# A change to a kernel

A Trainium2 kernel in Tile for eight cores. Each change is traced through the code before it is run; then its result is given, and at the end why.

## The inputs

From the reference program:

~~~python
D_MODEL = 1024
BATCH = 1
SEQ = 256
DEPTH = 2
CTX_LEN = 256
GRID_W = 64
ROPE_DIM = 32
ROPE_BASE = 10000.0
DA_HEADS = 6
DA_QK = ROPE_DIM
DA_V = 2 * DA_QK
NA_HEADS = 6
NA_DIM = 64
NA_KH = 8
NA_KW = 16
MLA_HEADS = 4
MLA_Q_RANK = 256
MLA_KV_RANK = 128
MLA_NOPE = 64
MLA_ROPE = ROPE_DIM
MLA_V = 64
MIX_WIDTH = DA_HEADS * DA_V + NA_HEADS * NA_DIM + MLA_HEADS * MLA_V
SPLITS = (DA_HEADS * 2 * DA_QK, DA_HEADS * 2 * DA_QK, DA_HEADS * DA_V,
          NA_HEADS * NA_DIM, NA_HEADS * NA_DIM, NA_HEADS * NA_DIM,
          MLA_Q_RANK, MLA_KV_RANK, MLA_ROPE)
W_IN_COLS = sum(SPLITS)
SPLIT_POINTS = tuple(int(v) for v in np.cumsum(SPLITS)[:-1])
DA_SCALE = DA_QK ** -0.5
NA_SCALE = NA_DIM ** -0.5
MLA_SCALE = (MLA_NOPE + MLA_ROPE) ** -0.5
D_FF = 2816
CONV_W = 3
Q_BLOCK = 128
LN_EPS = 1e-6
NEG_INF = -1e30
DEEPNORM_ALPHA = (2 * DEPTH) ** 0.25
DEEPNORM_BETA = (8 * DEPTH) ** -0.25
kernel_name = "hybrid_diffmla_natten_convffn_dit"
~~~

The reference program's inputs, by name, type and shape, before any split over the cores:

~~~text
x: bfloat16 [1, 256, 1024]
c: bfloat16 [1, 1024]
ctx: bfloat16 [1, 256, 1024]
c_ctx: bfloat16 [1024]
w_ada: bfloat16 [2, 1024, 6144]
b_ada: bfloat16 [2, 6144]
w_in: bfloat16 [2, 1024, 2720]
lam_q1: bfloat16 [2, 32]
lam_k1: bfloat16 [2, 32]
lam_q2: bfloat16 [2, 32]
lam_k2: bfloat16 [2, 32]
diff_norm_w: bfloat16 [2, 64]
na_rpb: bfloat16 [2, 6, 15, 31]
mla_q_norm_w: bfloat16 [2, 256]
mla_kv_norm_w: bfloat16 [2, 128]
w_uq: bfloat16 [2, 256, 384]
w_ukv: bfloat16 [2, 128, 512]
w_out: bfloat16 [2, 1024, 1024]
ln1_g: bfloat16 [2, 1024]
ln1_b: bfloat16 [2, 1024]
w_up: bfloat16 [2, 1024, 5632]
conv_w: bfloat16 [2, 3, 5632]
conv_b: bfloat16 [2, 5632]
w_down: bfloat16 [2, 2816, 1024]
ln2_g: bfloat16 [2, 1024]
ln2_b: bfloat16 [2, 1024]
~~~

## The kernel

This version passes the check below. Parts that the changes do not touch are left out, as marked.

~~~python
import math
import numpy as np
import ml_dtypes
import concourse.bass as bass
from concourse import mybir
A = mybir.AluOpType
AF = mybir.ActivationFunctionType
AX = mybir.AxisListType
BF = mybir.dt.bfloat16
H = mybir.dt.float16
FR = mybir.dt.float32r
F32 = mybir.dt.float32
# ... lines 13 to 27 left out
def _consts():
    bf = ml_dtypes.bfloat16
    ident = np.eye(128)
# ... lines 31 to 73 left out
def kernel(tc, ins, outs):
# ... lines 75 to 80 left out
    pid = nc.partition_id()
# ... lines 82 to 84 left out
    V, S, G, P, SY = nc.vector, nc.scalar, nc.gpsimd, nc.tensor, nc.sync
    with tc.sbuf_pool(name="sb", bufs=1) as sb, tc.psum_pool(name="ps", bufs=8) as pp:
        cnt = [0]
        def T(shape, dt, name, **kw):
            cnt[0] += 1
            return sb.tile(shape, dt, name=f"{name}_{cnt[0]}", **kw)
        def PS(dt=F32, cols=512):
            cnt[0] += 1
            return pp.tile([128, cols], dt, name=f"ps_{cnt[0]}", tag="b")
        crow = T([16, 128], BF, "crow")
        S.dma_start(out=crow[0:8, :], in_=ins["c"][0, :].rearrange("(k p) -> k p", p=128))
        S.dma_start(out=crow[8:16, :], in_=ins["c_ctx"][:].rearrange("(k p) -> k p", p=128))
        blkt = T([128, 128], F32, "blkt")
        SY.dma_start(out=blkt[:], in_=cf_d[:, 576:704])
        blk = blkt[:]
        cb = T([128, 512], BF, "cb")
        SY.dma_start(out=cb[:], in_=cb_d[:, :])
        ident, rot, perm, ones = (cb[:, i * 128:(i + 1) * 128] for i in range(4))
        cf = T([128, 576], F32, "cf")
        xraw = {}
        for s, nm in (("c", "ctx"), ("x", "x")):
            xraw[s] = T([128, 256], BF, "xraw" + s)
            S.dma_start(out=xraw[s][:], in_=ins[nm][0].rearrange("t (j f) -> j t f", j=4))
        cos, sin, mask = cf[:, 0:256], cf[:, 256:512], cf[:, 512:576]
        wada, win, wout, wup, wdn = {}, {}, {}, {}, {}
        def load_ada(l):
            wada[l] = T([128, 8, 768], BF, "wada", tag="wada", bufs=1)
            src = ins["w_ada"][l].rearrange("(k p) c -> p k c", p=128)
            for h in range(4):
                SY.dma_start(out=wada[l][:, 2 * h:2 * h + 2, :], in_=src[:, 2 * h:2 * h + 2, :])
        load_ada(0)
        brow = T([12, 128], BF, "brow")
# ... lines 117 to 122 stand in the diff
        zc = T([32, 127], BF, "zc")
        is_b = (pid + 2) >> 3
        is_7 = (pid + 1) >> 3
        head = nc.s_assert_within(pid - is_b * 6 - is_7, 0, 5)
        pair = nc.s_assert_within(is_7, 0, 1)
        SY.dma_start(out=zc[:], in_=z_d[:, 0:127])
        for ll in range(L):
            SY.dma_start(out=rp0[0:31, ll, :], in_=ins["na_rpb"][ll, bass.ds(head, 1), :, :].rearrange("o r d -> d (o r)"))
        csown = T([128, 2, 32], F32, "csown")
        for i in range(2):
            SY.dma_start(out=csown[64:96, i, :], in_=cf_d[64:96, bass.ds(pid * 32 + i * 256, 32)])
        SY.dma_start(out=cf[:], in_=cf_d[:, 0:576])
        def load_attn(l):
            w = ins["w_in"][l]
            wml[l] = T([128, 8, 448], BF, "wml")
# ... lines 138 to 143 left out
            for k in range(2):
                SY.dma_start(out=wuq[l][:, k, :, 0:96], in_=ins["w_uq"][l, k * 128:k * 128 + 128, bass.ds(pair * 192, 192)].rearrange("p (a c) -> p a c", a=2))
            SY.dma_start(out=wukv[l][:], in_=ins["w_ukv"][l, :, bass.ds(pair * 256, 256)])
        def load_win(l):
            w = ins["w_in"][l]
            win[l] = T([128, 8, 384], BF, "win")
            for dst, seg in enumerate((0, 3, 1, 4, 2, 5)):
                SY.dma_start(out=win[l][:, :, dst * 64:dst * 64 + 64], in_=w[:, bass.ds(head * 64 + seg * 384, 64)].rearrange("(k p) c -> p k c", p=128))
        def rot_cols(l):
            src = wml[l][:, :, 384:416].rearrange("p k (x h d) -> p k x h d", h=2, d=8)
            dst = wml[l][:, :, 416:448].rearrange("p k (x h d) -> p k x h d", h=2, d=8)
            pin(G.tensor_scalar(out=dst[:, :, :, 0, :], in0=src[:, :, :, 1, :], scalar1=-1.0, scalar2=None, op0=A.mult))
            G.tensor_copy(out=dst[:, :, :, 1, :], in_=src[:, :, :, 0, :])
            for c in range(2):
                src = wuq[l][:, c, :, 64:96].rearrange("p a (x h d) -> p a x h d", h=2, d=8)
                dst = wuq[l][:, c, :, 96:128].rearrange("p a (x h d) -> p a x h d", h=2, d=8)
# ... lines 160 to 166 stand in the diff
                SY.dma_start(out=t[:], in_=ins[nm][l].rearrange("(j f) -> j f", f=256).unsqueeze(1).broadcast_to([4, 32, 256]))
                lnp[l, nm] = t
        def load_out(l):
            wout[l] = T([128, 8, 1024], BF, "wout", tag="wout", bufs=1)
            src = ins["w_out"][l]
# ... lines 172 to 181 stand in the diff
                SY.dma_start(out=wup[l][:, :, h * 352:h * 352 + 352],
                             in_=ins["w_up"][l, :, bass.ds(pid * 352 + h * 2816, 352)].rearrange("(k p) c -> p k c", p=128))
            wdn[l] = T([128, 3, 1024], BF, "wdn", tag="wdn", bufs=1)
            SY.dma_start(out=wdn[l][:, 0:2, :], in_=ins["w_down"][l, 0:256, :].rearrange("(k p) c -> p k c", p=128))
            SY.dma_start(out=wdn[l][0:96, 2, :], in_=ins["w_down"][l, 256:352, :])
        mhalf = T([128, 2], F32, "mhalf")
        G.memset(mhalf[:], -0.5)
        idh = T([128, 128], H, "idh")
        V.tensor_copy(out=idh[:], in_=ident)
        idf = T([128, 128], F32, "idf")
        V.tensor_copy(out=idf[:], in_=ident)
# ... lines 193 to 195 left out
        onr = on1[:].bitcast(FR)
# ... lines 197 to 204 left out
        V.tensor_copy(out=blkr[:], in_=blk)
        sel = T([128, 32], F32, "sel")
        V.tensor_scalar(out=sel[:], in0=blk[:, 0:32], scalar1=1024.0, scalar2=None, op0=A.mult)
# ... lines 208 to 212 left out
        V.tensor_scalar(out=nblk[:], in0=blk, scalar1=-1.0, scalar2=None, op0=A.mult)
# ... lines 214 to 219 left out
        kall = T([128, 2, 512], H, "kall")
# ... lines 221 to 225 left out
        S.activation(out=cth[:], in_=pc[:, 0:16], func=AF.Tanh, scale=0.5)
        chf = T([128, 16], F32, "chf")
        V.tensor_scalar(out=chf[:], in0=pc[:, 0:16], scalar1=0.5, scalar2=None, op0=A.mult)
        silf = T([128, 16], F32, "silf")
        V.scalar_tensor_tensor(out=silf[:], in0=cth[:], scalar=1.0, in1=chf[:], op0=A.add, op1=A.mult)
        sil = T([128, 2, 2, 8], H, "sil")
        sv = silf[:].rearrange("p (c k) -> p c k", c=2)
        V.tensor_copy(out=sil[:, :, 0, :], in_=sv)
        V.tensor_tensor(out=sil[:, :, 1, :], in0=sv, in1=sil[:, :, 0, :], op=A.subtract)
        ada, adab, adar = {}, {}, {}
        def ada_layer(l):
            pa = PS()
            m = P.matmul(pa[:, 0:24], lhsT=ident, rhs=zero[:], start=True, stop=False)
            if l:
                pin(m)
# ... lines 241 to 250 stand in the diff
                cc.wait_inc(cc.sems[0], inc, acquire=[rcv[:]])
            adar[l] = rcv
            a = T([128, 48, 2], F32, "ada")
            V.tensor_copy(out=a[:].rearrange("p g c -> p (g c)"), in_=rcv[:].rearrange("p r f -> p (r f)"))
            for v in (1, 4):
                V.tensor_scalar(out=a[:, v * 8:v * 8 + 8, :], in0=a[:, v * 8:v * 8 + 8, :], scalar1=1.0, scalar2=None, op0=A.add)
            ab = T([128, 48, 2], H, "adab")
            V.tensor_copy(out=ab[:], in_=a[:])
            ada[l], adab[l] = a, ab
        gate = {}
        def make_gate(l, v, s):
            pg = PS()
# ... lines 263 to 272 left out
        pin = tc.keep_in_program_order
        def together(*gens):
            gens = list(gens)
            while gens:
                for g in list(gens):
                    try:
                        next(g)
                    except StopIteration:
                        gens.remove(g)
# ... lines 282 to 295 left out
        def norm_T(z, mean, rstd):
            n = T([128, 256], F32, "nrm", tag="nrm", bufs=2)
            V.tensor_scalar(out=n[:], in0=z, scalar1=mean, scalar2=rstd, op0=A.subtract, op1=A.mult)
            pt = PS()
# ... lines 300 to 302 left out
        def ag(snd, stream, name):
            rcv = T([128, 8, 256], BF, name, tag="hL", bufs=2)
            with tc.collective(replica_groups=GROUPS, shared_outs=[rcv[:]], sems=1, stream=stream) as cc:
                inc = cc.remote_dma_broadcast_einops(rcv[:], snd[:], remote_sem=cc.sems[0], repeat="R p f -> S p R f")
                cc.wait_inc(cc.sems[0], inc, acquire=[rcv[:]])
            return rcv
        def agk(snd, stream, name, nk=8):
            rcv = T([128, nk, 8, 32], H, name, tag=name, bufs=3 if name == "hT" else 2)
            with tc.collective(replica_groups=GROUPS, shared_outs=[rcv[:]], sems=1, stream=stream) as cc:
                inc = cc.remote_dma_broadcast_einops(rcv[:], snd[:].rearrange("p (k t) -> p k t", t=32), remote_sem=cc.sems[0], repeat="R p k t -> S p k R t")
                cc.wait_inc(cc.sems[0], inc, acquire=[rcv[:]])
            return rcv[:].rearrange("p k r t -> p k (r t)")
        def vecs(l, v, s):
            ci = 0 if s == "x" else 1
            a = ada[l][:, v * 8:v * 8 + 8, ci]
            return a.rearrange("p (j h) -> p h j", h=2)
        def mod_send(pt, l, vsh, s, stream, lo):
            sc = vecs(l, vsh + 1, s).unsqueeze(3).broadcast_to([128, 2, 4, 32])
            sh = vecs(l, vsh, s).unsqueeze(3).broadcast_to([128, 2, 4, 32])
# ... lines 322 to 336 stand in the diff
        hsl = {}
        def latents(l, s):
            h, hl = hsl[s]
            pl = PS()
            for step in range(4):
                hx, half = (h, hl)[step // 2], step % 2
                for g in range(4):
                    i = half * 4 + g
                    m = P.matmul(pl[g * 32:g * 32 + 32, 0:448], lhsT=hx[:, i * 32:i * 32 + 32], rhs=wml[l][:, 2 * g + half, :], start=(step == 0), stop=(step == 3))
                    if step == 0 and g == 0:
                        pn(m)
            yield
            pr = T([128, 384], FR, "partr", tag="partr", bufs=1)
            S.copy(out=pr[:], in_=pl[:, 0:384])
# ... lines 351 to 385 left out
            S.copy(out=t[96:128, 6, :], in_=t[64:96, 6, :])
            V.tensor_tensor(out=t[:, 3:6, :], in0=cs[:], in1=t[:, 0:3, :], op=A.subtract)
            yield
# ... lines 389 to 393 left out
        def norm0(s):
            st = T([128, 2], F32, "st")
            scr = T([128, 256], F32, "scr", tag="pt1", bufs=3)
            V.tensor_reduce(out=st[:, 0:1], in_=xraw[s][:], op=A.add, axis=AX.X)
            V.scalar_tensor_tensor(out=scr[:], in0=xraw[s][:], scalar=1.0, in1=xraw[s][:], op0=A.mult, op1=A.mult, accum_out=st[:, 1:2])
            yield
            mean, rstd = ln_stats(st)
# ... lines 401 to 408 stand in the diff
            load_win(0)
            lamt = T([128, 4, L, 32], BF, "lamt")
            for i, nm in enumerate(("lam_q1", "lam_k1", "lam_q2", "lam_k2")):
# ... lines 412 to 419 stand in the diff
                    r0 = 7 - (2 * qt + rq)
                    G.tensor_copy(out=rp[0:31, rq, :, qt, :], in_=rp0[0:31, :, r0:r0 + 4])
            for hf in range(2):
                pb = PS()
                for c in range(32):
                    ck = hf * 32 + c
                    for rq in range(2):
                        P.matmul(pb[rq * 64:rq * 64 + 64, c * 16:c * 16 + 16], lhsT=zc[0:31, 63 - ck:127 - ck],
# ... lines 428 to 431 left out
        def prep_a2():
            for o, pb, hf in bts:
                pin(V.tensor_tensor(out=o, in0=pb[:, :].rearrange("p (c s) -> p s c", s=16),
                                in1=mask[:, hf * 32:hf * 32 + 32].unsqueeze(1).broadcast_to([128, 16, 32]), op=A.add))
# ... lines 436 to 440 left out
        def load_rest():
            gt = T([1, 8], H, "gt", tag="gt", bufs=1)
            gd = SY.dma_start(out=gt[0:1, 0:8], in_=hL["x"][0:1, 0, 0:8])
            with tc.issue_after(gd.ins):
                load_out(0)
                load_ln(0, ("ln1_g", "ln1_b"))
                load_ada(1)
                load_ffn(0)
                load_ln(0, ("ln2_g", "ln2_b"))
# ... lines 450 to 481 stand in the diff
                ps = PS()
                for n, (q, k) in enumerate(qk):
                    P.matmul(ps[:, 0:nk], lhsT=q[:, qt * 128:qt * 128 + 128], rhs=k[:, 0:nk], start=(n == 0), stop=(n == n2 and bias is None))
                if bias is not None:
                    P.matmul(ps[:, 256:512], lhsT=ident, rhs=bias[:, qt, :], start=False, stop=True)
                m = T([128, 1], F32, "m", tag="m", bufs=8)
                V.tensor_reduce(out=m[:], in_=ps[:, 0:nk], op=A.max, axis=AX.X)
                ms.append(m)
            for qt in range(2):
                if on_act:
                    S.activation(out=dm[:, qt, :], in_=ident, func=AF.Identity, scale=ms[qt][:])
                else:
                    V.tensor_scalar(out=dm[:, qt, :], in0=ident, scalar1=ms[qt][:], scalar2=None, op0=A.mult)
# ... lines 495 to 501 stand in the diff
                    kt = kb * 2 + i
                    o = ps[:, i * 256:i * 256 + 256]
                    for n, (q, k) in enumerate(qk):
                        P.matmul(o, lhsT=k[:, kt * 128:kt * 128 + 128], rhs=q[:, :], start=(n == 0), stop=False)
                    if bias is not None and kt >= 2:
                        for qt in range(2):
                            P.matmul(ps[:, i * 256 + qt * 128:i * 256 + qt * 128 + 128], lhsT=bias[:, qt, (kt - 2) * 128:(kt - 1) * 128], rhs=ident, start=False, stop=False)
                    P.matmul(o, lhsT=onr, rhs=dm[:].rearrange("p a b -> p (a b)"), start=False, stop=True)
                S.activation(out=pt[:, kb * 2:kb * 2 + 2, :].rearrange("p a b -> p (a b)"), in_=ps[:, :], func=AF.Exp, scale=u["scale"])
            u["pt"] = pt
        def values(u, po, i, vs):
            nt = u["nk"] // 128
            for qt in range(2):
                for kt in range(nt):
                    P.matmul(po[:, qt, i, 0:65], lhsT=u["pt"][:, kt, qt * 128:qt * 128 + 128], rhs=va[:, kt, vs, 0:65], start=(kt == 0), stop=(kt == nt - 1))
        def to_mix(mt, mix, scale):
            pt = PS(H)
            for qt in range(2):
                P.transpose(pt[:, qt * 128:qt * 128 + 128], mt[:, qt, :], idh[:])
            if scale is None:
# ... lines 522 to 539 stand in the diff
            h = hT[s]
            w = win[l]
            ks = 256 if s == "x" else 0
            pqk = PS()
            for on, o in ((want_q, 0), (True, 128)):
                for i, (hh, j) in enumerate(KK):
                    if on:
                        m = P.matmul(pqk[:, o * 2:o * 2 + 256], lhsT=w[:, 2 * j + hh, o:o + 128], rhs=rhs_of(h, i), start=(i == 0), stop=(i == 7))
                        if s == "c" and i == 0:
                            pin(m)
            yield
            pv = PS()
            for tt in range(2):
                for i, (hh, j) in enumerate(KK):
                    m = P.matmul(pv[:, tt * 128:tt * 128 + 128], lhsT=h[:, i, tt * 128:tt * 128 + 128],
# ... lines 555 to 560 left out
            if s == "c":
                V.tensor_copy(out=kall[:, 0, 0:256], in_=pqk[:, 256:512])
                if want_q:
                    S.copy(out=qz[s, 0][0:32, :], in_=pqk[0:32, 0:256])
                    V.tensor_copy(out=qz[s, 1][32:64, :], in_=pqk[32:64, 0:256])
                    S.activation(out=qz[s, 2][64:128, :], in_=pqk[64:128, 0:256], func=AF.Copy, scale=0.125)
            else:
                raw = T([64, 512], H, "raw", tag="raw", bufs=1)
                S.copy(out=raw[:], in_=pqk[0:64, :])
                S.activation(out=qz[s, 2][64:128, :], in_=pqk[64:128, 0:256], func=AF.Copy, scale=0.125)
                S.copy(out=kall[64:128, 0, 256:512], in_=pqk[64:128, 256:512])
                pr = PS()
                P.matmul(pr[0:64, :], lhsT=rot[0:64, 0:64], rhs=raw[:], start=True, stop=True)
                t1 = T([64, 512], F32, "t1", tag="t1", bufs=1)
                t2 = T([64, 512], F32, "t2", tag="t2", bufs=1)
                c2 = cos[0:64, :].unsqueeze(1).broadcast_to([64, 2, 256])
                s2 = sin[0:64, :].unsqueeze(1).broadcast_to([64, 2, 256])
# ... lines 578 to 599 stand in the diff
            rec = T([128, 2, 3], F32, "rec", tag="rec3", bufs=2)
            V.reciprocal(out=rec[:, :, 0:2], in_=pv[:, :, :, 64])
            V.tensor_scalar(out=rec[:, :, 1], in0=rec[:, :, 1], scalar1=nlam[:, l:l + 1], scalar2=None, op0=A.mult)
            a = T([128, 2, 2, 64], F32, "a1", tag="a1", bufs=1)
            V.tensor_tensor(out=a[:], in0=pv[:, :, :, 0:64], in1=rec[:, :, 0:2].unsqueeze(3).broadcast_to([128, 2, 2, 64]), op=A.mult)
            d = T([128, 2, 64], F32, "a2", tag="a2", bufs=1)
            V.tensor_tensor(out=d[:], in0=a[:, :, 0, :], in1=a[:, :, 1, :], op=A.add)
            sq = T([128, 2, 64], F32, "sqa", tag="sqa", bufs=1)
            ss = T([128, 2], F32, "ssa", tag="ssa", bufs=2)
            for qt in range(2):
                V.scalar_tensor_tensor(out=sq[:, qt, :], in0=d[:, qt, :], scalar=1.0 / 64.0, in1=d[:, qt, :], op0=A.mult, op1=A.mult, accum_out=ss[:, qt:qt + 1])
            rs = T([128, 2], F32, "rs", tag="rs", bufs=4)
            V.tensor_scalar(out=ss[:], in0=ss[:], scalar1=EPS, scalar2=None, op0=A.add)
            G.tensor_tensor(out=rs[:], in0=ss[:], in1=mhalf[:], op=A.pow)
            values(us[2], pw, 0, 1)
            mt = T([128, 2, 128], H, "mt", tag="mt", bufs=2)
# ... lines 616 to 621 stand in the diff
            ks = 256 if s == "x" else 0
            kt0 = ks // 128
            G.tensor_copy(out=kall[64:128, :, ks:ks + 256], in_=lat[64:128, 6:7, :].broadcast_to([64, 2, 256]))
            if want_q:
                M = 128 if s == "x" else 96
                pqh = PS()
                for a in range(2):
                    for n in range(2):
                        for c in range(2):
                            P.matmul(pqh[0:M, a * 256:a * 256 + 256], lhsT=wuq[l][:, c, a, 0:M], rhs=lat[:, c + 3 * n, :],
                                     start=(n == 0 and c == 0), stop=(n == 1 and c == 1))
            pkn = PS()
            for a in range(2):
                for n in range(2):
                    P.matmul(pkn[0:64, a * 256:a * 256 + 256], lhsT=wukv[l][:, a * 128:a * 128 + 64], rhs=lat[:, 2 + 3 * n, :], start=(n == 0), stop=(n == 1))
            pv = PS()
# ... lines 638 to 643 left out
            if want_q:
# ... lines 645 to 649 left out
                else:
                    t1 = T([128, 2, 256], F32, "t1b", tag="t1", bufs=1)
                    t2 = T([128, 2, 256], F32, "t2b", tag="t2", bufs=1)
                    qr = t1[64:96]
                for a in range(2):
                    if s == "x":
                        V.tensor_tensor(out=t1[64:96, a], in0=pq2[64:96, a], in1=cos[64:96, :], op=A.mult)
                        V.tensor_tensor(out=t2[64:96, a], in0=pq2[96:128, a], in1=sin[96:128, :], op=A.mult)
                        V.tensor_tensor(out=t1[64:96, a], in0=t1[64:96, a], in1=t2[64:96, a], op=A.add)
                    S.copy(out=q1[0:64, a], in_=pq2[0:64, a])
                    S.copy(out=q1[64:96, a], in_=qr[:, a])
                    V.tensor_tensor(out=q1[96:128, a], in0=qr[:, a], in1=q1[64:96, a], op=A.subtract)
                S.copy(out=kall[0:64, :, kk], in_=pk2)
                V.tensor_tensor(out=q2[0:64], in0=pq2[0:64], in1=q1[0:64], op=A.subtract)
                G.tensor_copy(out=q2[64:128], in_=q1[0:64])
            else:
                S.copy(out=kall[0:64, :, kk], in_=pk2)
            V.tensor_tensor(out=kal2[64:128, :, kk], in0=pk2, in1=kall[0:64, :, kk], op=A.subtract)
            G.tensor_copy(out=kal2[0:64, :, kk], in_=kall[0:64, :, kk])
            S.copy(out=va[:, kt0:kt0 + 2, :, 0:64], in_=pvv.rearrange("p a (u d) -> p a u d", u=2))
            if want_q:
                return q1, q2
# ... lines 672 to 690 stand in the diff
            yield
# ... lines 692 to 698 stand in the diff
                return
            S.activation(out=t[:], in_=xo[:], func=AF.Square, accum_out=st[:, 3:4])
            yield
            mean, rstd = ln_stats(st[:, 2:4])
            yield
            pt = norm_T(xo[:], mean, rstd)
            yield
            if nm == "ln1":
                mod_send(pt, l, 3, s, s, False)
# ... lines 708 to 718 stand in the diff
                    P.matmul(py[j * 32:j * 32 + 32, 0:256], lhsT=rcv[:, r, :], rhs=wout[l][:, r, j * 256:j * 256 + 256], start=(r == 0), stop=(r == 7))
            return py
        def ffn(l, streams, hook):
            cw, hb = cvb[l]
            hid = {s: T([128, 3, 2, 128], H, "hid", tag="hid", bufs=2) for s in streams}
            us, out_r = {}, rcv_now
            def up(s, i):
                h = hT[s]
                o, n = CH[i]
                pu = PS()
                for gv in range(2):
                    for ii, (hh, j) in enumerate(KK):
                        c = gv * 352 + o
                        m = P.matmul(pu[0:n, gv * 256:gv * 256 + 256], lhsT=wup[l][:, 2 * j + hh, c:c + n], rhs=rhs_of(h, ii), start=(ii == 0), stop=(ii == 7))
# ... lines 733 to 737 left out
            def conv(s, i):
# ... lines 739 to 752 left out
                S.activation(out=gb[0:n, :], in_=pc2[0:n, 0:256], func=AF.Identity, scale=0.5, bias=hb[0:n, 2 * i:2 * i + 1])
                V.scalar_tensor_tensor(out=gb[0:n, :], in0=th[0:n, :], scalar=1.0, in1=gb[0:n, :], op0=A.add, op1=A.mult)
                for b in range(2):
                    V.scalar_tensor_tensor(out=hid[s][0:n, i, b, :].rearrange("p (r t) -> p r t", t=16),
                                           in0=pc2[0:n, 256:512].rearrange("p (r t) -> p r t", t=32)[:, :, b * 16:b * 16 + 16],
                                           scalar=cw[0:n, 2 * i + 1, 3:4],
                                           in1=gb[0:n, :].rearrange("p (r t) -> p r t", t=32)[:, :, b * 16:b * 16 + 16], op0=A.add, op1=A.mult)
            py = {}
            def down(s, i):
                o, n = CH[i]
                for b in range(2):
                    for hf in range(2):
                        if i == 0:
                            py[s, b, hf] = PS()
                        P.matmul(py[s, b, hf][:, :], lhsT=hid[s][0:n, i, b, :], rhs=wdn[l][0:n, i, hf * 512:hf * 512 + 512], start=(i == 0), stop=(i == 2))
# ... lines 768 to 775 stand in the diff
                                                         rearrange="R (S t) (c f) -> S (t c) R f", sizes=dict(c=8, f=256, t=16))
                    cc.wait_inc(cc.sems[0], inc, acquire=[rcv[:]])
                out_r[s] = rcv
            if len(streams) == 2:
                c, x = streams
                seq = [(up, c, 0), (up, c, 1), (conv, c, 0), (up, c, 2), (conv, c, 1), (up, x, 0), (conv, c, 2), (up, x, 1), (conv, x, 0),
                       (down, c, 0), (down, c, 1), (down, c, 2), (send, c), (up, x, 2), (conv, x, 1), (hook, 0), (conv, x, 2), (hook, 1),
                       (down, x, 0), (down, x, 1), (down, x, 2), (send, x), (hook, 2)]
            else:
                (x,) = streams
                seq = [(up, x, 0), (up, x, 1), (conv, x, 0), (up, x, 2), (conv, x, 1), (conv, x, 2),
# ... lines 787 to 798 left out
        res = {s: xraw[s] for s in "xc"}
        for l in range(L):
            streams = "cx" if l == 0 else "x"
            mix = {s: T([128, 256], H, "mix") for s in streams}
# ... lines 803 to 819 left out
            if l == 0:
                load_rest()
                lprod = T([128, 2, L, 32], F32, "lprod")
                pin(V.tensor_tensor(out=lprod[:, 0], in0=lamt[:, 0], in1=lamt[:, 1], op=A.mult))
                pin(V.tensor_tensor(out=lprod[:, 1], in0=lamt[:, 2], in1=lamt[:, 3], op=A.mult))
                lsum = T([128, 2, L], F32, "lsum")
                V.tensor_reduce(out=lsum[:], in_=lprod[:], op=A.add, axis=AX.X)
                lexp = T([128, 2, L], F32, "lexp")
                S.activation(out=lexp[:], in_=lsum[:], func=AF.Exp)
                nlam = T([128, L], F32, "nlam")
                V.tensor_tensor(out=nlam[:], in0=lexp[:, 1, :], in1=lexp[:, 0, :], op=A.subtract)
                dnf = T([128, L], F32, "dnf")
                G.memset(dnf[:], 1.0)
                for ll in range(L):
# ... lines 834 to 862 stand in the diff
            for s in streams:
                make_gate(l, 5, s)
            nres = {}
            pc = {}
            def hook(i):
                PN[0] = True
                if i == 0:
                    ps = ffn_sum(rcv_now["c"])
                    pc["c"] = post(l, "ln2", ps[:, 0:256], "c", x1["c"][:], nres)
                elif i == 1:
                    next(pc["c"])
                else:
                    for _ in pc["c"]:
                        pass
            rcv = ffn(l, streams, hook)
# ... lines 878 to 897 left out
            res = nres
        fin = T([128, 256], BF, "fin")
        V.tensor_copy(out=fin[:], in_=res["x"][:])
# ... lines 901 to 903 left out
~~~

## The check

Each version is built for the chip and then run in the instruction-level simulator with its race detector on. The run must end, and the outputs must be finite and agree with the reference within bounds. A version can fail by a data race, a semaphore race, a deadlock, NaN or inf, wrong values, a read of memory that it has not written, or a refusal by the build. The simulator fills memory that was never written with NaN and refuses most reads of bytes that still belong to an earlier tile. Tile gives a tile its slot at its first write; tiles of one tag take their slots in the order in which the code first writes them, while other ready work may be reordered; a deadlock over slots is found when the kernel is built.

## Change 1, to the kernel above

~~~diff
--- before.py
+++ after.py
@@ -117,6 +117,12 @@
         S.dma_start(out=brow[:], in_=ins["b_ada"].rearrange("l (i p) -> (l i) p", p=128))
         bsel = T([12, 48], BF, "bsel")
         S.dma_start(out=bsel[:], in_=z_d[0:12, 127:175])
+        lnp, conv = {}, {}
+        def load_conv(l, eng):
+            conv[l] = T([4, 704], BF, "conv")
+            eng.dma_start(out=conv[l][0:3, :].rearrange("p (h c) -> p h c", h=2), in_=ins["conv_w"][l].rearrange("r (h c) -> r h c", h=2)[:, :, bass.ds(pid * 352, 352)])
+            eng.dma_start(out=conv[l][3:4, :].rearrange("p (h c) -> p h c", h=2), in_=ins["conv_b"][l:l + 1].rearrange("r (h c) -> r h c", h=2)[:, :, bass.ds(pid * 352, 352)])
+        load_conv(0, S)
         wuq, wukv, gcat, wml = {}, {}, {}, {}
         rp0 = T([32, L, 15], BF, "rp0")
         rp = T([32, 2, L, 2, 4], BF, "rp")
@@ -160,7 +166,6 @@
                 G.tensor_scalar(out=dst[:, :, :, 0, :], in0=src[:, :, :, 1, :], scalar1=-1.0, scalar2=None, op0=A.mult)
                 G.tensor_copy(out=dst[:, :, :, 1, :], in_=src[:, :, :, 0, :])
         load_attn(0)
-        lnp, conv = {}, {}
         def load_ln(l, nms):
             for nm in nms:
                 t = T([128, 256], BF, nm)
@@ -172,10 +177,6 @@
             SY.dma_start(out=wout[l][0:64, 0:6, :], in_=src[0:384, :].rearrange("(r p) c -> p r c", p=64))
             SY.dma_start(out=wout[l][64:128, 0:6, :], in_=src[384:768, :].rearrange("(r p) c -> p r c", p=64))
             SY.dma_start(out=wout[l][:, 6:8, :], in_=src[768:1024, :].rearrange("(r p) c -> p r c", p=128))
-        def load_conv(l):
-            conv[l] = T([4, 704], BF, "conv")
-            SY.dma_start(out=conv[l][0:3, :].rearrange("p (h c) -> p h c", h=2), in_=ins["conv_w"][l].rearrange("r (h c) -> r h c", h=2)[:, :, bass.ds(pid * 352, 352)])
-            SY.dma_start(out=conv[l][3:4, :].rearrange("p (h c) -> p h c", h=2), in_=ins["conv_b"][l:l + 1].rearrange("r (h c) -> r h c", h=2)[:, :, bass.ds(pid * 352, 352)])
         def load_ffn(l):
             wup[l] = T([128, 8, 704], BF, "wup", tag="wup", bufs=1)
             for h in range(2):
@@ -241,10 +242,15 @@
             for k in range(8):
                 for i in range(6):
                     o = pa[:, 4 * i:4 * i + 4]
-                    P.matmul(o, lhsT=wada[l][:, k, i * 128:i * 128 + 128], rhs=sil[:, :, :, k].rearrange("p c h -> p (c h)"), start=False, stop=False)
+                    m = P.matmul(o, lhsT=wada[l][:, k, i * 128:i * 128 + 128], rhs=sil[:, :, :, k].rearrange("p c h -> p (c h)"), start=False, stop=False)
+                    if l and i == 0:
+                        pin(m)
+                yield
             P.matmul(pa[:, 0:24], lhsT=brow[:, :], rhs=bsel[:, l * 24:l * 24 + 24], start=False, stop=True)
             snd = T([128, 12], F32, "adas")
             V.tensor_reduce(out=snd[:], in_=pa[:, 0:24].rearrange("p (a h) -> p a h", h=2), op=A.add, axis=AX.X)
+            if l == 0:
+                conv_diag(0, V)
             rcv = T([128, 8, 12], F32, "adar")
             with tc.collective(replica_groups=GROUPS, shared_outs=[rcv[:]], sems=1, stream="a") as cc:
                 inc = cc.remote_dma_broadcast_einops(rcv[:], snd[:], remote_sem=cc.sems[0], repeat="R p f -> S p R f")
@@ -322,15 +328,15 @@
             t = T([128, 2, 4, 32], F32, "modt", tag="modt", bufs=2)
             V.tensor_tensor(out=t[:], in0=pt[:, 0:256].rearrange("p (h j t) -> p h j t", h=2, j=4), in1=sc, op=A.mult)
             if not lo:
-                h = T([128, 256], H, "hsnd")
+                h = T([128, 256], H, "hsnd", tag="hsnd", bufs=3)
                 V.tensor_tensor(out=h[:].rearrange("p (h j t) -> p h j t", h=2, j=4), in0=t[:], in1=sh, op=A.add)
                 hT[s] = agk(h, stream, "hT")
                 return
             V.tensor_tensor(out=t[:], in0=t[:], in1=sh, op=A.add)
             tf = t[:].rearrange("p h j t -> p (h j t)")
-            h = T([128, 256], H, "hsnd")
+            h = T([128, 256], H, "hsnd", tag="hsnd", bufs=3)
             V.tensor_copy(out=h[:], in_=tf)
-            hl = T([128, 256], H, "hlsnd")
+            hl = T([128, 256], H, "hlsnd", tag="hlsnd", bufs=2)
             hT[s] = agk(h, stream, "hT")
             V.tensor_tensor(out=hl[:], in0=tf, in1=h[:], op=A.subtract)
             hsl[s] = (h, hl)
@@ -401,8 +407,33 @@
             yield
             pts[s] = norm_T(xraw[s][:], mean, rstd)
             yield
+        CH = [(0, 128), (128, 128), (256, 96)]
+        dg, cvb = {}, {}
+        def conv_prep(l):
+            pcv = PS()
+            for i, (o, n) in enumerate(CH):
+                for h in range(2):
+                    c = (i * 2 + h) * 4
+                    P.matmul(pcv[0:n, c:c + 4], lhsT=conv[l][0:4, h * 352 + o:h * 352 + o + n], rhs=ident[0:4, 0:4], start=True, stop=True)
+            cw = T([128, 6, 4], F32, "cw")
+            V.memset(cw[:], 0.0)
+            V.tensor_copy(out=cw[:, 0:4, :], in_=pcv[:, 0:16].rearrange("p (a b) -> p a b", b=4))
+            V.tensor_copy(out=cw[0:96, 4:6, :], in_=pcv[0:96, 16:24].rearrange("p (a b) -> p a b", b=4))
+            hb = T([128, 6], F32, "hb")
+            V.tensor_scalar(out=hb[:], in0=cw[:, :, 3], scalar1=0.5, scalar2=None, op0=A.mult)
+            cvb[l] = (cw, hb)
+            dg[l] = T([128, 6, 3, 128], BF, "dg")
+        def conv_diag(l, eng):
+            cw = cvb[l][0]
+            for i in range(6):
+                for t in range(3):
+                    m = eng.tensor_scalar(out=dg[l][:, i, t, :], in0=ident, scalar1=cw[:, i, t:t + 1], scalar2=None, op0=A.mult)
+                    if l == 0 and i + t == 0:
+                        pin(m)
         together(norm0("c"), norm0("x"))
-        ada_layer(0)
+        conv_prep(0)
+        for _ in ada_layer(0):
+            pass
         gt0 = T([1, 8], F32, "gt0", tag="gt", bufs=1)
         gd0 = SY.dma_start(out=gt0[:], in_=adar[0][0:1, 0, 0:8])
         with tc.issue_after(gd0.ins):
@@ -412,8 +443,7 @@
                 SY.dma_start(out=lamt[:, i, :, :], in_=ins[nm][:, :].partition_broadcast(128))
             dnw = T([64, L], BF, "dnw")
             SY.dma_start(out=dnw[:], in_=ins["diff_norm_w"][:, :].rearrange("l d -> d l"))
-            load_conv(0)
-            load_conv(1)
+            load_conv(1, SY)
         def prep_a():
             for rq in range(2):
                 for qt in range(2):
@@ -450,32 +480,13 @@
                 load_attn(1)
                 load_win(1)
                 load_ln(1, ("ln1_g", "ln1_b", "ln2_g", "ln2_b"))
-        CH = [(0, 128), (128, 128), (256, 96)]
-        dg, cvb = {}, {}
-        def conv_prep(l):
-            pcv = PS()
-            for i, (o, n) in enumerate(CH):
-                for h in range(2):
-                    c = (i * 2 + h) * 4
-                    P.matmul(pcv[0:n, c:c + 4], lhsT=conv[l][0:4, h * 352 + o:h * 352 + o + n], rhs=ident[0:4, 0:4], start=True, stop=True)
-            cw = T([128, 6, 4], F32, "cw")
-            V.memset(cw[:], 0.0)
-            V.tensor_copy(out=cw[:, 0:4, :], in_=pcv[:, 0:16].rearrange("p (a b) -> p a b", b=4))
-            V.tensor_copy(out=cw[0:96, 4:6, :], in_=pcv[0:96, 16:24].rearrange("p (a b) -> p a b", b=4))
-            hb = T([128, 6], F32, "hb")
-            V.tensor_scalar(out=hb[:], in0=cw[:, :, 3], scalar1=0.5, scalar2=None, op0=A.mult)
-            cvb[l] = (cw, hb)
-            dg[l] = T([128, 6, 3, 128], BF, "dg")
-        def conv_diag(l, eng):
-            cw = cvb[l][0]
-            for i in range(6):
-                for t in range(3):
-                    eng.tensor_scalar(out=dg[l][:, i, t, :], in0=ident, scalar1=cw[:, i, t:t + 1], scalar2=None, op0=A.mult)
+        pts0 = [T([128, 4, 256], H, "ptx") for _ in range(2)]
+        dms0 = [T([128, 2, 128], FR, "dmx") for _ in range(3)]
         def units(qks, nk, scale, biases):
             return [dict(qk=qk, nk=nk, scale=sc, bias=b) for qk, sc, b in zip(qks, scale, biases)]
-        def scores(u, on_act):
+        def scores(u, i, on_act):
             qk, nk, bias = u["qk"][:1], u["nk"], u["bias"]
-            dm = T([128, 2, 128], FR, "dm", tag="dm", bufs=4)
+            dm = dms0[i] if nk == 512 else T([128, 2, 128], FR, "dm", tag="dm", bufs=3)
             n2 = len(qk) - 1
             ms = []
             for qt in range(2):
@@ -495,7 +506,7 @@
             u["dm"] = dm
         def probs(u):
             qk, nk, bias, dm = u["qk"], u["nk"], u["bias"], u["dm"]
-            pt = T([128, 4, 256], H, "pt", tag="pt", bufs=3)
+            pt = u.get("pt") or T([128, 4, 256], H, "pt", tag="pt", bufs=2)
             for kb in range(nk // 256):
                 ps = PS()
                 for i in range(2):
@@ -522,18 +533,6 @@
                 S.copy(out=mix[:], in_=pt[:, 0:256])
             else:
                 V.tensor_scalar(out=mix[:], in0=pt[:, 0:256], scalar1=scale, scalar2=None, op0=A.mult)
-        def run_units(us, vss):
-            po = PS()
-            pv = po[:, 0:2 * len(us) * 66].rearrange("p (q u d) -> p q u d", q=2, d=66)
-            n = len(us)
-            probs(us[0])
-            for i in range(1, n):
-                probs(us[i])
-                values(us[i - 1], pv, i - 1, vss[i - 1])
-            values(us[n - 1], pv, n - 1, vss[n - 1])
-            rec = T([128, 2, n], F32, "rec", tag="rec%d" % n, bufs=2)
-            V.reciprocal(out=rec[:], in_=pv[:, :, :, 64])
-            return pv, rec
         def rhs_of(h, i):
             return h[:, i, :]
         def proj_a(l, s, want_q):
@@ -578,22 +577,24 @@
                 V.tensor_tensor(out=t1[:].rearrange("p (a b) -> p a b", a=2), in0=pqk[0:64, :].rearrange("p (a b) -> p a b", a=2), in1=c2, op=A.mult)
                 V.tensor_tensor(out=t2[:].rearrange("p (a b) -> p a b", a=2), in0=pr[0:64, :].rearrange("p (a b) -> p a b", a=2), in1=s2, op=A.mult)
                 V.tensor_tensor(out=qz[s, 0][0:32, :], in0=t1[0:32, 0:256], in1=t2[0:32, 0:256], op=A.add)
+                V.tensor_tensor(out=kall[0:64, 0, 256:512], in0=t1[:, 256:512], in1=t2[:, 256:512], op=A.add)
                 V.tensor_tensor(out=qz[s, 1][32:64, :], in0=t1[32:64, 0:256], in1=t2[32:64, 0:256], op=A.add)
-                V.tensor_tensor(out=kall[0:64, 0, 256:512], in0=t1[:, 256:512], in1=t2[:, 256:512], op=A.add)
         def scores_a(l, s):
             nk = 512 if s == "x" else 256
             k = kall[:, 0, :]
             us = units([[(qz[s, i][:], k)] for i in range(3)], nk, (DA_SCALE, DA_SCALE, 1.0),
                        (None, None, Bt[:, l] if s == "x" else None))
-            for u in us:
-                scores(u, True)
+            for i, u in enumerate(us):
+                scores(u, i, True)
             return us
         def finish_a(l, us, mix):
+            for i in range(2):
+                us[i]["pt"] = pts0[i] if us[i]["nk"] == 512 else None
+                probs(us[i])
+            yield
             po, po2 = PS(), PS()
             pv = po[:, 0:264].rearrange("p (q u d) -> p q u d", q=2, d=66)
             pw = po2[:, 0:132].rearrange("p (q u d) -> p q u d", q=2, d=66)
-            probs(us[0])
-            probs(us[1])
             values(us[0], pv, 0, 0)
             values(us[1], pv, 1, 0)
             probs(us[2])
@@ -616,6 +617,7 @@
             V.tensor_tensor(out=mt[:, :, 0:64], in0=d[:], in1=rs[:].unsqueeze(2).broadcast_to([128, 2, 64]), op=A.mult)
             V.reciprocal(out=rec[:, :, 2:3], in_=pw[:, :, :, 64])
             V.tensor_tensor(out=mt[:, :, 64:128], in0=pw[:, :, 0, 0:64], in1=rec[:, :, 2:3].broadcast_to([128, 2, 64]), op=A.mult)
+            yield
             to_mix(mt, mix, dnf[:, l:l + 1])
         def proj_b(l, s, want_q):
             lat = hL[s]
@@ -672,19 +674,29 @@
         def scores_b(l, s, qs):
             nk = 512 if s == "x" else 256
             us = units([[(qs[0][:, a, :], kall[:, a, :]), (qs[1][:, a, :], kal2[:, a, :])] for a in range(2)], nk, (MLA_SCALE,) * 2, (None,) * 2)
-            for u in us:
-                scores(u, False)
+            for i, u in enumerate(us):
+                scores(u, i, False)
             return us
         def finish_b(l, us, mix):
-            pv, rec = run_units(us, (0, 1))
+            us[0]["pt"] = pts0[0] if us[0]["nk"] == 512 else None
+            probs(us[0])
+            yield
+            po = PS()
+            pv = po[:, 0:264].rearrange("p (q u d) -> p q u d", q=2, d=66)
+            probs(us[1])
+            values(us[0], pv, 0, 0)
+            values(us[1], pv, 1, 1)
+            rec = T([128, 2, 2], F32, "rec", tag="rec2", bufs=2)
+            V.reciprocal(out=rec[:], in_=pv[:, :, :, 64])
             mt = T([128, 2, 128], H, "mt", tag="mt", bufs=2)
             V.tensor_tensor(out=mt[:].rearrange("p q (u d) -> p q u d", u=2), in0=pv[:, :, :, 0:64], in1=rec[:].unsqueeze(3).broadcast_to([128, 2, 2, 64]), op=A.mult)
+            yield
             to_mix(mt, mix, None)
         def post(l, nm, py, s, xin, out_d):
             g, lg, lb = gate[l, 2 if nm == "ln1" else 5, s], lnp[l, nm + "_g"], lnp[l, nm + "_b"]
             t = T([128, 256], F32, "pt1", tag="pt1", bufs=3)
             V.tensor_tensor(out=t[:], in0=py, in1=g[:], op=A.mult)
-            z = T([128, 256], F32, "pz", tag="pz", bufs=3)
+            z = T([128, 256], F32, "pz", tag="pz", bufs=2)
             st = T([128, 4], F32, "pst")
             V.scalar_tensor_tensor(out=z[:], in0=xin, scalar=ALPHA, in1=t[:], op0=A.mult, op1=A.add, accum_out=st[:, 0:1])
             S.activation(out=t[:], in_=z[:], func=AF.Square, accum_out=st[:, 1:2])
@@ -692,7 +704,7 @@
             mean, rstd = ln_stats(st)
             V.scalar_tensor_tensor(out=z[:], in0=z[:], scalar=mean, in1=lg[:], op0=A.subtract, op1=A.mult)
             yield
-            xo = T([128, 256], F32, "xo", tag="xo", bufs=4)
+            xo = T([128, 256], F32, "xo", tag="xo", bufs=3)
             V.scalar_tensor_tensor(out=xo[:], in0=z[:], scalar=rstd, in1=lb[:], op0=A.mult, op1=A.add, accum_out=st[:, 2:3])
             out_d[s] = xo
             if nm == "ln2" and l == L - 1:
@@ -708,11 +720,13 @@
             else:
                 mod_send(pt, l + 1, 0, s, s, True)
             yield
-        def out_proj(l, s, mix):
+        def send_mix(s, mix):
             rcv = T([128, 8, 32], H, "mixr")
             with tc.collective(replica_groups=GROUPS, shared_outs=[rcv[:]], sems=1, stream=s) as cc:
                 inc = cc.remote_dma_broadcast_einops(rcv[:], mix[:].rearrange("p (s t) -> p s t", t=32), remote_sem=cc.sems[0], rearrange="R p S f -> S p R f")
                 cc.wait_inc(cc.sems[0], inc, acquire=[rcv[:]])
+            return rcv
+        def out_proj(l, rcv):
             py = PS()
             for r in range(8):
                 for j in range(4):
@@ -768,8 +782,8 @@
             def send(s):
                 ysnd = T([128, 2, 1024], H, "ysnd", tag="ysnd", bufs=2)
                 for b in range(2):
-                    S.copy(out=ysnd[:, b, 0:512], in_=py[s, b, 0][:, :])
-                    V.tensor_copy(out=ysnd[:, b, 512:1024], in_=py[s, b, 1][:, :])
+                    V.tensor_copy(out=ysnd[:, b, 0:512], in_=py[s, b, 0][:, :])
+                    S.copy(out=ysnd[:, b, 512:1024], in_=py[s, b, 1][:, :])
                 rcv = T([128, 8, 256], H, "yr", tag="hL", bufs=2)
                 with tc.collective(replica_groups=GROUPS, shared_outs=[rcv[:]], sems=1, stream=s) as cc:
                     inc = cc.remote_dma_broadcast_einops(rcv[:], ysnd[:].rearrange("p a b -> p (a b)"), remote_sem=cc.sems[0],
@@ -834,29 +848,48 @@
                     li = 0.8 - 0.6 * math.exp(-0.3 * ll)
                     V.tensor_scalar(out=nlam[:, ll:ll + 1], in0=nlam[:, ll:ll + 1], scalar1=-li, scalar2=None, op0=A.add)
                     pin(V.tensor_scalar(out=dnf[0:64, ll:ll + 1], in0=dnw[:, ll:ll + 1], scalar1=1.0 - li, scalar2=None, op0=A.mult))
-                conv_prep(0)
+            fin = {}
             with tc.If(pid < 6) as arm:
                 for _ in proj_a(l, "x", True):
                     pass
                 us = {s: scores_a(l, s) for s in streams}
+                fa = {s: finish_a(l, us[s], mix[s]) for s in streams}
                 if l == 0:
-                    conv_diag(0, G)
-                for s in streams:
-                    finish_a(l, us[s], mix[s])
+                    next(fa["c"])
+                    next(fa["c"])
+                    next(fa["x"])
+                    next(fa["c"], None)
+                else:
+                    for _ in fa["x"]:
+                        pass
             with arm.Else():
                 qs = {s: proj_b(l, s, s in streams) for s in "cx"}
                 us = {s: scores_b(l, s, qs[s]) for s in streams}
-                for s in streams:
-                    finish_b(l, us[s], mix[s])
+                fb = {s: finish_b(l, us[s], mix[s]) for s in streams}
                 if l == 0:
-                    conv_diag(0, V)
+                    next(fb["c"])
+                    next(fb["c"])
+                    next(fb["x"])
+                    next(fb["c"], None)
+                else:
+                    for _ in fb["x"]:
+                        pass
+            mr = {}
+            if l == 0:
+                mr["c"] = send_mix("c", mix["c"])
+                with tc.If(pid < 6) as arm:
+                    for _ in fa["x"]:
+                        pass
+                with arm.Else():
+                    for _ in fb["x"]:
+                        pass
+            mr["x"] = send_mix("x", mix["x"])
             x1 = {}
             for s in streams:
                 make_gate(l, 2, s)
-            py = {s: out_proj(l, s, mix[s]) for s in streams}
-            together(*[post(l, "ln1", py[s][:, 0:256], s, res[s][:], x1) for s in streams])
+            py = {s: out_proj(l, mr[s]) for s in streams}
+            together(*[post(l, "ln1", py[s][:, 0:256], s, res[s][:], x1) for s in streams], *([ada_layer(1)] if l == 0 else []))
             if l == 0:
-                ada_layer(1)
                 conv_prep(1)
                 conv_diag(1, G)
                 rot_cols(1)
~~~

### Trace

1. Hunks, in order.
   - `load_conv(0, S)` moves up onto the scalar queue; the old definition and the old `lnp, conv` line go.
   - `ada_layer` becomes a generator. It pins one matmul per `k` when `l` is 1, and calls `conv_diag(0, V)` for layer 0.
   - `hsnd` and `hlsnd` become tagged, with 3 and 2 slots.
   - `conv_prep` and `conv_diag` move ahead; `conv_prep(0)` now runs before `ada_layer(0)`.
   - `pts0` (two) and `dms0` (three) are new persistent tiles. Tag `dm` goes 4 to 3, `pt` 3 to 2, `pz` 3 to 2, `xo` 4 to 3.
   - `run_units` goes, and two `V` adds in `proj_a` swap.
   - `finish_a` and `finish_b` become generators; the layer-0 x part is split over two `If` blocks.
   - `out_proj` splits into `send_mix` and `out_proj`. The `ysnd` halves swap engines.
   - `ada_layer(1)` joins `together`.

2. Names. Does `ada_layer` call something undefined? `conv_diag` is a local of `kernel`, and its `def` precedes `for _ in ada_layer(0)`. `pin` is bound before that call too. `conv_diag(0, V)` reads `cvb[0]` and `dg[0]`, both set by `conv_prep(0)` one line earlier. `CH` is bound before `conv_prep(0)`. `fin = {}` is overwritten later by `fin = T(...)` and never read as a dict.

3. Conv data. `conv[0]` is `[4, 704]`: rows 0:3 from `conv_w`, row 3 from `conv_b`, both by `load_conv(0, S)`. The last core takes columns 7*352 = 2464 to 2816, inside one half. The scalar queue is a hardware DMA issuer and the copy neither casts (both sides keep the form used before) nor transposes. The matmuls read `conv[l][0:4, ...]`, a tracked read of both DMA writes. `cw` is fully zeroed, then the 96-row tail is filled, so `cw[:, i, t:t+1]` is defined for 128 rows. `conv_diag` on `V` has one SBUF tensor and a [128,1] fp32 scalar, which is legal.

4. Is `dg[0]` still ready for the FFN? It was built in either arm; now it is built once, unconditionally, in `ada_layer(0)`. The FFN comes later and dependencies on `dg[0]` are tracked.

5. PSUM slots around `conv_prep(0)`. `pts["c"]` and `pts["x"]` can hold two of eight, `pcv` one, `pa` one, and the early conditioning tile one. That is five; `pcv` ends with the copies to `cw`.

6. `ada_layer(1)` inside `together`. Trip 1 writes the zero matmul, the six matmuls of `k=0`, and yields; a middle trip does `k=4`; trip 8 does `k=7`; trip 9 runs `brow`, the reduce and the collective. `pa` stays open over these trips. Can a `first_mm` clear its bits? The Trainium skill's PSUM page says a first matmul clears bits of its own 2 KiB bank only; `py` and `norm_T` tiles have other banks, since each `PS()` is one bank. Besides tiles made in left-out lines, those of `together` are `py` c, `py` x, `pa` and two transposes: five at most. Pins follow program order and so do slot first-writes, so these two orders by themselves form no cycle. The `post` generators with `ln1` use `ada[0]`; `ada[1]` is complete when `together` returns, before the `ln2` posts.

7. Tag `hsnd`, three slots. Writes: l0 c #1, l0 x #2, ln1 c #3, ln1 x #4, ln2 c #5, ln2 x #6, l1 ln1 x #7. #4 needs #1 free; #1 is read by its broadcast and by `latents(0, "c")`, both earlier in code and needed before attention. #5 needs #2, read by `latents(0, "x")`, also earlier. #6 needs #3 sent. Is the source of a remote broadcast safe to reuse? `ysnd` with `bufs=2` already has three uses as a broadcast source, and the release depends on all accessors, the remote DMA included. `hlsnd` #3 needs #1, last read by `latents` of layer 0. No wait points forward.

8. `xo`, three slots: x1 c, x1 x, nres c, then nres x takes a slot of x1 c, whose last use is the `z` line of the c `ln2` post in hook 0. That line precedes the x post. Layer 1's x1 takes a free slot: those of x1 x, read last by the x `ln2` post, and nres c are free by then. Its final `xo` takes another; nres c was read last by its norm. `pz` has two: c and x in `together`; the third waits for the first `xo` write, which does not need the third.

9. `dm`, three slots: in the first arm c units take three, x units take `dms0[0..2]`. `probs` of c consumes the three. The Else arm needs two. `pt`, two slots: c units 0 and 1 fill both; unit 2 is written after `values(us[0], pv, 0, 0)` in code, which frees the first. Does x then need more? Its units 0 and 1 use `pts0`; unit 2 takes `pt` in the second `If`.

10. Generator order for layer 0, first arm: c next (probs 0, 1), c next (values to `mt`), x next (probs 0, 1 into `pts0`), c next (`to_mix`, ends, default `None`). `mix["c"]` is written in both arms before `send_mix("c", ...)`. The second `If` tests the same `pid < 6`, so a core resumes the half it started. No `PS` tile is held across the first yield of x: `po, po2` are made after it.

11. Is state of the suspended x half overwritten? `us` is rebound in Else, but each generator already holds its list as an argument. `kal2`, `qz`, `dms0` are next written in layer 1's `If`, and `va`, `kall` in layer 1 too, by `proj_a` of c before that `If`; all of this is after the second `If` in code, so those writes must wait. All four 256-column blocks of `pts0` are written since `nk` is 512. The left-out allocation of `q1, q2` is not visible, but their next allocation is also layer 1. Layer 1 drains `fa["x"]` or `fb["x"]` whole in one arm.

12. Collectives. Every core issues c then x, outside the conditionals, so the c send sits between the blocks on all eight. Each `with tc.collective` opens and closes without a yield inside, with its own fresh `mixr`. `ada_layer(1)` uses stream `"a"`, as before, and all cores run the same order.

13. Removed `run_units`: its inline form in `finish_b` keeps `rec` tag `rec2`, 264 columns of a 512-column bank, and the same reads. `send` still fills columns 0:512 and 512:1024 of `ysnd`. The swapped adds in `proj_a` write disjoint ranges.

14. Space per partition: added 2*2048 + 3*1024 = 7168. Removed: `pt` 2048, `dm` 1024, `pz` 1024, `xo` 1024, `hsnd` 4*512 and `hlsnd` 2*512 = 3072. That is 8192, a net fall of 1024 bytes.

15. Forecast: no fault follows from the printed lines. The riskiest new access is the second `If` reading `pts0` and `va` from the first; the same `pid < 6` test and the tiles being persistent close it. The remaining doubt is how tracking carries over two conditionals with a collective between them. A pass is expected.

Verdict before the run: it passes the check (chance of passing: 82 in 100).

### Result

The version passed the check.

## Why change 1 passed

A near version deadlocked:

~~~text
concourse.bass_interp.DeadlockException: Deadlock detected!
Tile pt_236_1156 (needed by I-1162, InstActivation from kernel.py::519) is waiting for a slot of tag 'pt' of pool 'sb' (bufs=3); all of that tag's slots are held by pt_184_935, pt_187_948, pt_231_1113.
If the tiles on a line above must be live at the same time, raise bufs= for their tag or give some of them another tag.
Core 0, ins I-1187, InstMatmult from kernel.py::525 deadlocked waiting for instruction I-1162, InstActivation from kernel.py::519 to complete in instruction I-1187
[cut]
~~~

From that version to this one (the hunks that bear on the fault; 2 others are left out):

~~~diff
--- before.py
+++ after.py
@@ -481,9 +481,11 @@
                 load_win(1)
                 load_ln(1, ("ln1_g", "ln1_b", "ln2_g", "ln2_b"))
+        pts0 = [T([128, 4, 256], H, "ptx") for _ in range(2)]
+        dms0 = [T([128, 2, 128], FR, "dmx") for _ in range(3)]
         def units(qks, nk, scale, biases):
             return [dict(qk=qk, nk=nk, scale=sc, bias=b) for qk, sc, b in zip(qks, scale, biases)]
-        def scores(u, on_act):
+        def scores(u, i, on_act):
             qk, nk, bias = u["qk"][:1], u["nk"], u["bias"]
-            dm = T([128, 2, 128], FR, "dm", tag="dm", bufs=6)
+            dm = dms0[i] if nk == 512 else T([128, 2, 128], FR, "dm", tag="dm", bufs=3)
             n2 = len(qk) - 1
             ms = []
@@ -505,5 +507,5 @@
         def probs(u):
             qk, nk, bias, dm = u["qk"], u["nk"], u["bias"], u["dm"]
-            pt = T([128, 4, 256], H, "pt", tag="pt", bufs=3)
+            pt = u.get("pt") or T([128, 4, 256], H, "pt", tag="pt", bufs=2)
             for kb in range(nk // 256):
                 ps = PS()
@@ -583,14 +585,15 @@
             us = units([[(qz[s, i][:], k)] for i in range(3)], nk, (DA_SCALE, DA_SCALE, 1.0),
                        (None, None, Bt[:, l] if s == "x" else None))
-            for u in us:
-                scores(u, True)
+            for i, u in enumerate(us):
+                scores(u, i, True)
             return us
         def finish_a(l, us, mix):
+            for i in range(2):
+                us[i]["pt"] = pts0[i] if us[i]["nk"] == 512 else None
+                probs(us[i])
+            yield
             po, po2 = PS(), PS()
             pv = po[:, 0:264].rearrange("p (q u d) -> p q u d", q=2, d=66)
             pw = po2[:, 0:132].rearrange("p (q u d) -> p q u d", q=2, d=66)
-            probs(us[0])
-            probs(us[1])
-            yield
             values(us[0], pv, 0, 0)
             values(us[1], pv, 1, 0)
@@ -672,12 +675,13 @@
             nk = 512 if s == "x" else 256
             us = units([[(qs[0][:, a, :], kall[:, a, :]), (qs[1][:, a, :], kal2[:, a, :])] for a in range(2)], nk, (MLA_SCALE,) * 2, (None,) * 2)
-            for u in us:
-                scores(u, False)
+            for i, u in enumerate(us):
+                scores(u, i, False)
             return us
         def finish_b(l, us, mix):
+            us[0]["pt"] = pts0[0] if us[0]["nk"] == 512 else None
+            probs(us[0])
+            yield
             po = PS()
             pv = po[:, 0:264].rearrange("p (q u d) -> p q u d", q=2, d=66)
-            probs(us[0])
-            yield
             probs(us[1])
             values(us[0], pv, 0, 0)
~~~

Layer 0 suspends x's attention between two `tc.If(pid < 6)` blocks, with `send_mix("c", mix["c"])` between them. Both arms are built into one program, so the tiles that the arms leave open count together against a tag's slots.

In the near version those tiles came from tag `pt`, `bufs=3`. The arm with `finish_a` left two, `pt_184_935` and `pt_187_948`; the Else arm left one, likely `pt_231_1113`. The numbering fits: two `PS()` of that `probs`, one in `to_mix` and the `mixr` tile come before `pt_236_1156`, which is x's `probs(us[2])` in the second `If`. The message shows all three slots held and I-1162 waiting for a fourth. The values matmuls that read the first two precede it in the code but had not released the slots; likely a slot carried into a conditional is not freed inside its arm (no printed line states this).

Here `us[i]["pt"] = pts0[i] if us[i]["nk"] == 512 else None`, and its twin in `finish_b`, put the suspended tiles in persistent storage. Tag `pt` then holds only tiles written and read within one block, and its two slots suffice. `dms0` does the same for the x `dm` tiles, and `po, po2` are now made after the yield. The rule comes from the message.

On a chip. No chip run of this version is shown, and a pass in the simulator leaves that open.

The trace in hindsight. The forecast was right. Steps 9 to 11 decided it: x's suspended units use `pts0`. They did not add up what both arms leave open together, which is what filled the near version's tag.

Step 8 is false in "the `z` line of the c `ln2` post in hook 0": hook 0 only creates the generator, and `next(pc["c"])` in hook 1 runs that line. It still precedes the x post, so the slot conclusion stands.

Steps 5 and 11 rested partly on left-out lines. The pass settles, for the simulator, step 15's doubt over tracking across the two conditionals and the collective.

To carry over. When work is suspended between two conditionals, add up per tag the tiles that every arm leaves open at the join, and check that the second conditional's first write under that tag still has a slot without relying on a release inside its own arm.
